# A change to a kernel

A Trainium2 kernel in raw Bass. Each change is traced through the code before it is run; then its result is given, and at the end why.

## The inputs

From the reference program:

~~~python
D_MODEL = 2048
BATCH = 1
SEQ = 512
DEPTH = 1
DEC_BATCH = 8
DEC_SEQ = 1
PAST_LEN = 512
PAGE_SIZE = 128
ATTN_HEADS = 8
ATTN_HEAD_DIM = 128
IDX_HEADS = 16
IDX_HEAD_DIM = 64
TOPK_MAX = 256
Q_BLOCK = 128
RET_HEADS = 8
RET_DK = 128
RET_DV = 128
RET_CHUNK = 128
ROPE_BASE = 10000.0
D_FF = 4 * D_MODEL
EPS = 1e-6
MIX_WIDTH = ATTN_HEADS * ATTN_HEAD_DIM + RET_HEADS * RET_DV
PROJ_SPLITS = (ATTN_HEADS * ATTN_HEAD_DIM, ATTN_HEAD_DIM, ATTN_HEAD_DIM,
               IDX_HEADS * IDX_HEAD_DIM, IDX_HEAD_DIM, IDX_HEADS,
               RET_HEADS * RET_DK, RET_HEADS * RET_DK, RET_HEADS * RET_DV, RET_HEADS * RET_DV)
PROJ_WIDTH = sum(PROJ_SPLITS)
kernel_name = 'dsa_retention_parallel_hybrid_step'
_drawn_inputs = setup_inputs
def setup_inputs(seed: int = 0) -> dict:
    key = jax.random.key(seed)
    ks = jax.random.split(key, 17)
    n_pages = PAST_LEN // PAGE_SIZE
    used = DEC_BATCH * n_pages
    n_pool = used + max(1, used // 4)
    f32 = jnp.float32
    gamma = 1.0 - jnp.exp2(-5.0 - jnp.arange(RET_HEADS, dtype=f32))
    ret_std = jnp.sqrt(1.0 / (1.0 - gamma ** 2)) * (RET_DK ** -0.5)
    page_table = jax.random.permutation(ks[6], n_pool)[:used].reshape(DEC_BATCH, n_pages).astype(jnp.int32)
    return {
        'x_prompt': jax.random.normal(ks[0], (BATCH, SEQ, D_MODEL), f32),
        'x_sample': jax.random.normal(ks[1], (DEC_BATCH, DEC_SEQ, D_MODEL), f32),
        'cache_k': jax.random.normal(ks[2], (n_pool, PAGE_SIZE, ATTN_HEAD_DIM), f32),
        'cache_v': jax.random.normal(ks[3], (n_pool, PAGE_SIZE, ATTN_HEAD_DIM), f32),
        'cache_idx_k': jax.random.normal(ks[4], (n_pool, PAGE_SIZE, IDX_HEAD_DIM), f32),
        'state_ret': jax.random.normal(ks[5], (DEC_BATCH, RET_HEADS, RET_DK, RET_DV), f32) * ret_std[None, :, None, None],
        'page_table': page_table,
        'norm1_g': 1.0 + 0.02 * jax.random.normal(ks[7], (D_MODEL,), f32),
        'w_in': jax.random.normal(ks[8], (D_MODEL, PROJ_WIDTH), f32) * (D_MODEL ** -0.5),
        'idx_k_norm_g': 1.0 + 0.02 * jax.random.normal(ks[9], (IDX_HEAD_DIM,), f32),
        'idx_k_norm_b': 0.02 * jax.random.normal(ks[10], (IDX_HEAD_DIM,), f32),
        'w_out': jax.random.normal(ks[11], (MIX_WIDTH, D_MODEL), f32) * (MIX_WIDTH ** -0.5),
        'norm2_g': 1.0 + 0.02 * jax.random.normal(ks[12], (D_MODEL,), f32),
        'w_up': jax.random.normal(ks[13], (D_MODEL, D_FF), f32) * (D_MODEL ** -0.5),
        'w_down': jax.random.normal(ks[14], (D_FF, D_MODEL), f32) * (D_FF ** -0.5),
        'final_norm_g': 1.0 + 0.02 * jax.random.normal(ks[15], (D_MODEL,), f32),
    }
def setup_inputs(seed=0):
    import zlib
    import numpy as np
    out = dict(_drawn_inputs(seed))
    spreads = {}
    factors = {'norm2_g': 3.364, 'final_norm_g': 2.733}
    for name, (base, spread) in spreads.items():
        noise = np.random.default_rng([zlib.crc32(name.encode()), seed]).standard_normal(out[name].shape)
        drawn = base * np.exp(spread * noise) if base else spread * noise
        out[name] = __import__('jax').numpy.asarray(drawn.astype(out[name].dtype))
    for name, factor in factors.items():
        out[name] = (out[name] * factor).astype(out[name].dtype)
    return out
~~~

## The kernel

This version passes the check below. Parts that the changes do not touch are left out, as marked.

~~~python
from contextlib import ExitStack, contextmanager
import concourse.bass as bass
from concourse import mybir
P = 128
D = 2048
KT = D // P
NP_, NS = 512, 8
T = NP_ + NS
HT = T // 2
QB = NP_ // P
NH = 8
IH, ID = 16, 64
TOPK = 128
PAGES = 4
CL = PAGES * P
CW = CL + 2
DFF = 4 * D
CH = 8
NCHUNK = DFF // (CH * P)
EPS = 1e-6
MASKED = -1e30
TAKEN = -3.0e38
OFF_QA, OFF_KA, OFF_VA, OFF_QI = 0, 1024, 1152, 1280
OFF_KI, OFF_QR, OFF_KR, OFF_VR, OFF_GR = 2304, 2384, 3408, 4432, 5456
KIWI = ID + IH
RING = 4
TILE_QI, TILE_QA, TILE_HEAD, TILE_OUT, TILE_MLP = 3, 11, 19, 51, 67
TAKEN0 = 2
UNITS = 2 * TILE_MLP + NCHUNK * (2 * CH + KT)
F32, F32R, BF16, I32 = mybir.dt.float32, mybir.dt.float32r, mybir.dt.bfloat16, mybir.dt.int32
ALU = mybir.AluOpType
ACT = mybir.ActivationFunctionType
X = mybir.AxisListType.X
def unit_of(tile):
    return 2 * tile
class Chain:
    def __init__(self, eng, sem):
        self.eng, self.sem, self.n, self.at = eng, sem, 0, 0
    def __call__(self, ins):
        ins.then_inc(self.sem, 1)
        self.n += 1
        self.eng.wait_ge(self.sem, self.at + self.n)
    @contextmanager
    def loop(self, count, per):
        at, n = self.at, self.n
        with self.eng.Fori(0, count) as i:
            self.at, self.n = at + i * per, n
            yield i
            assert self.n - n == per, f"{self.n - n} steps in a round, not {per}"
        self.at, self.n = at, n + count * per
def build(nc, x_prompt, x_sample, cache_k, cache_v, cache_idx_k, state_ret, page_table, norm1_g, w_in,
# ... lines 52 to 54 left out
    with ctx:
        BASE = 16512
        def at(name, offset, shape, dt=F32):
            return nc.alloc_sbuf_tensor_at(name, shape, dt, offset=BASE + offset)
        def sem(name):
            return ctx.enter_context(nc.semaphore(name))
        a_hi = at("a_hi", 0, [P, KT, T], F32R)
        a_lo = at("a_lo", 33280, [P, KT, T], F32R)
        w_raw = at("w_raw", 66560, [P, 2, 8, P])
        w_hi = at("w_hi", 74752, [P, RING, 8, P], F32R)
        w_lo = at("w_lo", 91136, [P, RING, 8, P], F32R)
        M0 = 107520
        mix = at("mix", M0, [P, KT, T])
# ... lines 68 to 73 left out
        xr = at("xr", R0, [P, KT, T])
# ... lines 75 to 85 left out
        rq = at("rq", R0, [P, T])
        rk = at("rk", R0 + 2080, [P, T])
        rv = at("rv", R0 + 4160, [P, T])
        rg = at("rg", R0 + 6240, [P, T])
        dh = at("dh", R0 + 8320, [P, NP_])
        ro = at("ro", R0 + 10368, [P, T])
        rs = at("rs", R0 + 12448, [P, NS, P])
# ... lines 93 to 101 left out
        const, ones, gcol, rb, kt, vtok, vs, kit, wi, am, st, pt_i = small.values()
# ... lines 103 to 124 left out
        sd_h = at("sd_h", H0, [P, 1280])
        pt_h = at("pt_h", H0 + 5120, [P, 1280])
        vbd = at("vbd", H0 + 5120, [NS, NS, P])
        ktok = at("ktok", H0 + 10240, [P, QB, P])
        rst = at("rst", H0 + 10240, [P, P])
        ks_tok = at("ks_tok", H0 + 12288, [NS, P])
        vtok_r = at("vtok_r", H0 + 12800, [P, QB, P])
        vs_tok = at("vs_tok", H0 + 14848, [NS, P])
        qc = at("qc", H0 + 15360, [P, NP_])
        t2 = at("t2", H0 + 17408, [P, T])
# ... lines 135 to 147 left out
        G = ctx.enter_context(nc.psum_tensor("product", [P, 4, 512], F32))
        B = ctx.enter_context(nc.psum_tensor("banks", [P, 4, 512], F32))
        def pair(p, rows=P):
            return G[0:rows, 2 * p:2 * p + 2, 0:HT]
        def halves(x):
            return x.rearrange("p (a b) -> p a b", a=2)
        def one(i):
            return bass.ds(i, 1)
        def row(x, i):
            return x[:, one(i), :].rearrange("p o n -> p (o n)")
        QOFF = [0, 128, 384, 768]
        KOFF = [0, 512, 896, 1152]
        xt_dram = nc.dram_tensor("x_transposed", (P, KT * T), F32).ap()
        s_raw = [sem(f"weights_loaded_{u}") for u in range(2)]
        s_hi, s_lo, s_used = sem("weights_hi"), sem("weights_lo"), sem("weights_used")
        s_evac = sem("tile_taken")
# ... lines 164 to 183 left out
                "head_exp", "head_p", "decay_loaded", "state_loaded", "prompt_state_stored",
                "sample_state_stored", "ret_v", "values_diagonal", "ret_squared", "gate_tanh",
                "ret_sqrt", "head_done"))
        (s_t1h, s_t1, s_xb, s_n2, s_n2m, s_n2v, s_n2s, s_rb2, s_t2h, s_t2, s_b, s_nf, s_nfm, s_nfv, s_nfs, s_yt,
         s_yx, s_ye, s_out, s_chain) = (
            sem(n) for n in (
                "mixed_hi", "mixed_lo", "x_back", "sum2", "sum2_spread", "var2", "sqrt2", "rms2_ready", "h2_hi",
                "h2_lo", "hidden_ready", "sumf", "sumf_spread", "varf", "sqrtf", "y_scaled", "y_turned",
                "y_taken", "y_stored", "vector_step"))
        block = ctx.enter_context(nc.Block())
        @block.sync
        def _(sp):
            def load_unit(slot, n, src, cols=P):
                if not isinstance(n, int) or n >= 2:
                    sp.wait_ge(s_lo, n - 1)
                sp.dma_start(w_raw[:, slot, :, 0:cols], src.rearrange("(k p) c -> p k c", p=P)).then_inc(s_raw[slot], 16)
            def rows(w, half, col, cols=P):
                return w[half * 1024:half * 1024 + 1024, bass.ds(col, cols)]
            sp.dma_start(pt_i[:, :], page_table.rearrange("b j -> (b j)")[None, :]).then_inc(s_pt, 16)
# ... lines 203 to 227 left out
                    load_unit(u % 2, unit_of(TILE_QA) + 4 * i + u, rows(w_in, u % 2, OFF_QA + 256 * i + P * (u // 2)))
            with sp.Fori(0, NH) as i:
                for u in range(8):
                    off = (OFF_QR, OFF_KR, OFF_VR, OFF_GR)[u // 2]
                    load_unit(u % 2, unit_of(TILE_HEAD) + 8 * i + u, rows(w_in, u % 2, off + P * i))
                    if u == 2:
                        sp.wait_ge(s_head, i + 1)
                        sp.dma_start(dh[:, :], decay[one(i), :, :].rearrange("a p n -> (a p) n")).then_inc(s_dh, 16)
                        sp.wait_ge(s_rso, 16 * i + 16)
                        sp.dma_start(rs[:, :, :], state_ret[:, one(i), :, :].rearrange("b a d e -> d (b a) e")
                                     ).then_inc(s_rs, 16)
                sp.wait_ge(s_xd, 24 * i + TAKEN0 + 19)
                sp.dma_start(rs_p[0, one(i), :, :].rearrange("a d e -> (a d) e"), rst[:, :]).then_inc(s_rst, 16)
                sp.wait_ge(s_xd, 24 * i + TAKEN0 + 21)
                sp.dma_start(rs_s[:, one(i), :, :].rearrange("b a d e -> d (b a) e"), rs[:, :, :]).then_inc(s_rso, 16)
            with sp.Fori(0, KT // 2) as i:
                for u in range(4):
                    load_unit(u % 2, unit_of(TILE_OUT) + 4 * i + u, rows(w_out, u % 2, 256 * i + P * (u // 2)))
# ... lines 246 to 254 left out
            sp.wait_ge(s_kvo, 64)
            sp.wait_ge(s_rst, 16 * NH + 16)
            sp.wait_ge(s_rso, 16 * NH + 16)
            sp.wait_ge(s_out, 16 * 5)
        @block.gpsimd
        def _(pool):
            def low(n, slot, raw, cols=P):
                pool.wait_ge(s_hi, n + 1)
                pool.wait_ge(s_raw[raw], 16 * (n // 2 + 1) if isinstance(n, int) else 0)
                nc.gpsimd.tensor_tensor(w_lo[:, slot, :, 0:cols], w_raw[:, raw, :, 0:cols],
                                        w_hi[:, slot, :, 0:cols].bitcast(F32), ALU.subtract).then_inc(s_lo, 1)
            for n in range(6):
                low(n, n % RING, n % 2, KIWI if n >= 4 else P)
            with pool.Fori(0, (UNITS - 6) // RING) as i:
                for u in range(RING):
                    n = 6 + 4 * i + u
                    slot, raw = (6 + u) % RING, u % 2
                    pool.wait_ge(s_hi, n + 1)
                    pool.wait_ge(s_raw[raw], 16 * (2 * i + 3 + u // 2 + 1))
                    nc.gpsimd.tensor_tensor(w_lo[:, slot, :, :], w_raw[:, raw, :, :],
                                            w_hi[:, slot, :, :].bitcast(F32), ALU.subtract).then_inc(s_lo, 1)
        @block.tensor
        def _(pe):
            def unit(n, slot, hi, lo, out, first, last, k0=0, cols=P, ready=None, ready_at=0):
                pe.wait_ge(s_lo, n + 1)
                for k in range(8):
                    if ready is not None:
                        pe.wait_ge(ready, ready_at + k0 + k + 1)
                    for part, (w, a) in enumerate(((w_hi, hi), (w_hi, lo), (w_lo, hi))):
                        for half in range(2):
                            last_mm = nc.tensor.matmul(
                                out[:, half, :], w[:, slot, k, 0:cols], a[:, k0 + k, half * HT:(half + 1) * HT],
                                start=(first and k == 0 and part == 0), stop=(last and k == 7 and part == 2))
                return last_mm
            def tile(m, m_static, n, base_unit, cols=P, ready=None, between=None):
                out = pair(m_static % 2)[0:cols]
                if m_static >= 2:
                    pe.wait_ge(s_evac, m - 1)
                a = unit(n, base_unit % RING, a_hi, a_lo, out, True, False, 0, cols, ready)
                a.then_inc(s_used, 1)
                if between:
                    between()
                b = unit(n + 1, (base_unit + 1) % RING, a_hi, a_lo, out, False, True, 8, cols, ready)
                b.then_inc(s_used, 1)
            def turn(out, x, n):
                return nc.tensor.transpose(out, x, ident[0:n, 0:n])
            def mm(out, lhsT, rhs, start=True, stop=True):
                return nc.tensor.matmul(out, lhsT, rhs, start=start, stop=stop, skip_group_check=True)
# ... lines 303 to 417 left out
            last.then_inc(s_so, 1)
            pe.wait_ge(s_head, 1)
            with pe.Fori(0, NH) as i:
                m0, n0 = TILE_HEAD + 4 * i, unit_of(TILE_HEAD) + 8 * i
                e0 = 24 * i
                def head_tile(u, between=None):
                    tile(m0 + u, TILE_HEAD + u, n0 + 2 * u, unit_of(TILE_HEAD) + 2 * u, between=between)
                def fill(e):
                    pe.wait_ge(s_xd, e0 + TAKEN0 + max(e - 3, 0))
                    return e % 4
                head_tile(0)
                pe.wait_ge(s_qc, i + 1)
                for b in range(QB):
                    x = fill(b)
                    mm(B[:, x, 0:P * (b + 1)], qc[:, b * P:(b + 1) * P], kt[:, 0:P * (b + 1)]).then_inc(s_xp, 1)
                head_tile(1)
                pe.wait_ge(s_pn, i + 1)
                for k in range(QB):
                    x = fill(4 + k)
                    for b in range(k, QB):
                        last = turn(B[:, x, (b - k) * P:(b - k + 1) * P],
                                    p_h[:, QOFF[b] + k * P:QOFF[b] + (k + 1) * P], P)
                    last.then_inc(s_xp, 1)
                pe.wait_ge(s_rk, i + 1)
                for k in range(QB):
                    x = fill(8 + k)
                    mm(B[:, x, 0:NP_ - k * P], rk[:, k * P:(k + 1) * P], rq[:, k * P:NP_]).then_inc(s_xp, 1)
                x = fill(12)
                for k in range(QB):
                    last = mm(B[:, x, k * P:NP_], vtok[:, k, :], pt_h[:, KOFF[k]:KOFF[k] + NP_ - k * P],
                              start=(k == 0), stop=(k == QB - 1))
                last.then_inc(s_xp, 1)
                x = fill(13)
                for k in range(QB):
                    last = turn(B[:, x, k * P:(k + 1) * P], rk[:, k * P:(k + 1) * P], P)
                last.then_inc(s_xp, 1)
                turn(B[0:NS, fill(14), 0:P], rk[:, NP_:T], P).then_inc(s_xp, 1)
                head_tile(2)
                pe.wait_ge(s_evac, m0 + 3)
                x = fill(15)
                for k in range(QB):
                    last = turn(B[:, x, k * P:(k + 1) * P], rv[:, k * P:(k + 1) * P], P)
                last.then_inc(s_xp, 1)
                turn(B[0:NS, fill(16), 0:P], rv[:, NP_:T], P).then_inc(s_xp, 1)
                x = fill(17)
                pe.wait_ge(s_xd, e0 + TAKEN0 + 16)
                for k in range(QB):
                    last = mm(B[:, x, k * P:NP_], vtok_r[:, k, :], sd_h[:, KOFF[k]:KOFF[k] + NP_ - k * P],
                              start=(k == 0), stop=(k == QB - 1))
                last.then_inc(s_xp, 1)
                x = fill(18)
                for k in range(QB):
                    last = mm(B[:, x, 0:P], ktok[:, k, :], vtok_r[:, k, :], start=(k == 0), stop=(k == QB - 1))
                last.then_inc(s_xp, 1)
                pe.wait_ge(s_vbd, i + 1)
                for j in range(2):
                    x = fill(19 + j)
                    mm(B[:, x, :], ks_tok[:, :], vbd[:, 4 * j:4 * j + 4, :]).then_inc(s_xp, 1)
                def sample_output():
                    x = fill(21)
                    pe.wait_ge(s_xd, e0 + TAKEN0 + 21)
                    for b in range(NS):
                        last = mm(B[:, x, b:b + 1], rs[:, b, :], rq[:, NP_ + b:NP_ + b + 1])
                    last.then_inc(s_xp, 1)
                head_tile(3, between=sample_output)
                pe.wait_ge(s_sq, 2 * i + 2)
                for half in range(2):
                    mm(B[:, fill(22 + half), 0:HT], ones[:, :], rv[:, half * HT:(half + 1) * HT]).then_inc(s_xp, 1)
            with pe.Fori(0, KT // 2) as i:
                for u in range(2):
                    tile(TILE_OUT + 2 * i + u, TILE_OUT + u, unit_of(TILE_OUT) + 4 * i + 2 * u,
                         unit_of(TILE_OUT) + 2 * u, ready=s_t1)
            pe.wait_ge(s_n2, KT + 1)
            for half in range(2):
                last = mm(B[:, half, 0:HT], ones[:, :], ssum[:, half * HT:(half + 1) * HT])
            last.then_inc(s_n2m, 1)
            with pe.Fori(0, NCHUNK) as c:
                m0, n0 = TILE_MLP + 24 * c, unit_of(TILE_MLP) + 32 * c
# ... lines 496 to 521 left out
        def _(act):
            def high(n, slot, raw, cols=P, first=False):
                act.wait_ge(s_raw[raw], 16 * (n // 2 + 1) if isinstance(n, int) else n)
                if not first:
                    act.wait_ge(s_used, n - 3)
                nc.scalar.copy(w_hi[:, slot, :, 0:cols], w_raw[:, raw, :, 0:cols]).then_inc(s_hi, 1)
            def high_at(base, four_i, u):
                act.wait_ge(s_raw[u % 2], 8 * four_i + 16 * ((base + u) // 2 + 1))
                act.wait_ge(s_used, four_i + base + u - 3)
                nc.scalar.copy(w_hi[:, (base + u) % RING, :, :], w_raw[:, u % 2, :, :]).then_inc(s_hi, 1)
            def act_fn(out, in_, fn, **kw):
                return nc.scalar.activation(out, in_, fn, **kw)
# ... lines 534 to 598 left out
            for b in range(NS):
# ... lines 600 to 602 left out
                nc.scalar.copy(kt_b[:, b % 2, 0:CL], B[:, b % 2, :])
                nc.scalar.copy(kt_b[:, b % 2, CL:CL + 1], kt[:, NP_ + b:NP_ + b + 1]).then_inc(s_ak, 1)
            act.wait_ge(s_nms, 1)
            act_fn(p_s[:, :], p_s[:, :], ACT.Exp, bias=st[0:64, 42:43], accum_out=st[0:64, 43:44]).then_inc(s_exps, 1)
            with act.Fori(0, NH) as i:
                base, i8 = unit_of(TILE_HEAD) + 2, 8 * i
                def swap(m, done):
                    act.wait_ge(s_used, 2 * m + 2)
                    p = m_pair
                    nc.scalar.copy(t2[0:64, :].rearrange("p (a b) -> p a b", a=2), G[64:128, 2 * p:2 * p + 2, 0:HT])
                    nc.scalar.copy(t2[64:128, :].rearrange("p (a b) -> p a b", a=2), G[0:64, 2 * p:2 * p + 2, 0:HT]
                                   ).then_inc(s_swap, 1)
                high_at(base, i8, 0)
                high_at(base, i8, 1)
                act.wait_ge(s_head, i + 1)
                m_pair = TILE_HEAD % 2
                swap(TILE_HEAD + 4 * i, 0)
                for b in range(QB):
                    act.wait_ge(s_nm, 4 * i + b + 1)
                    n = slice(QOFF[b], QOFF[b] + P * (b + 1))
                    act_fn(p_h[:, n], p_h[:, n], ACT.Exp, bias=st[:, 25 + b:26 + b],
                           accum_out=st[:, 29 + b:30 + b]).then_inc(s_exp, 1)
                high_at(base, i8, 2)
                high_at(base, i8, 3)
                act.wait_ge(s_rq, i + 1)
                m_pair = (TILE_HEAD + 1) % 2
                swap(TILE_HEAD + 1 + 4 * i, 1)
                high_at(base, i8, 4)
                high_at(base, i8, 5)
                act.wait_ge(s_xd, 24 * i + TAKEN0 + 18)
                act_fn(rv[:, 0:NP_], ro[:, 0:NP_], ACT.Square).then_inc(s_sq, 1)
                high_at(base, i8, 6)
                high_at(base, i8, 7)
                act.wait_ge(s_xd, 24 * i + TAKEN0 + 22)
                act_fn(rv[:, NP_:T], ro[:, NP_:T], ACT.Square).then_inc(s_sq, 1)
                act.wait_ge(s_evac, TILE_HEAD + 4 * i + 4)
                act_fn(t2[:, :], rg[:, :], ACT.Tanh, scale=0.5).then_inc(s_th, 1)
                act.wait_ge(s_xd, 24 * i + TAKEN0 + 24)
                act_fn(rk[:, :], rv[:, :], ACT.Sqrt).then_inc(s_hs, 1)
            act.wait_ge(s_head, NH + 1)
            act.dma_start(xr[:, :, :].rearrange("p k t -> p (k t)"), xt_dram).then_inc(s_xb, 16)
            act.wait_ge(s_used, unit_of(TILE_OUT))
            for k in range(KT):
                nc.scalar.copy(a_hi[:, k, :], mix[:, k, :]).then_inc(s_t1h, 1)
            with act.Fori(0, KT // 2) as i:
                for u in range(4):
                    high_at(unit_of(TILE_OUT) + 2, 4 * i, u)
            act.wait_ge(s_evac, TILE_MLP)
            for k in range(KT):
                act_fn(a_hi[:, k, :], xr[:, k, :], ACT.Identity, scale=g2[:, k:k + 1]).then_inc(s_t2h, 1)
            act.wait_ge(s_n2v, 1)
            act_fn(ny[:, :], nv[:, :], ACT.Sqrt).then_inc(s_n2s, 1)
            first = unit_of(TILE_MLP) + 2
            with act.Fori(0, (UNITS - first) // 4) as i:
                for u in range(4):
                    high_at(first, 4 * i, u)
            for u in range((UNITS - first) % 4):
                high_at(first, (UNITS - first) // 4 * 4, u)
            act.wait_ge(s_nfv, 1)
            act_fn(ny[:, :], nv[:, :], ACT.Sqrt).then_inc(s_nfs, 1)
            for q in range(4):
                act.wait_ge(s_yx, 4 * q + 4)
# ... lines 665 to 672 left out
        def _(dve):
            v = nc.vector
            step = Chain(dve, s_chain)
            def newton(y, var, t):
                step(v.reciprocal(y, y))
                step(v.tensor_tensor(t, var, y, ALU.mult))
                step(v.tensor_tensor(t, t, y, ALU.mult))
                step(v.tensor_scalar(t, t, -0.5, 1.5, ALU.mult, ALU.add))
                step(v.tensor_tensor(y, y, t, ALU.mult))
# ... lines 682 to 706 left out
            def scaled(out, m, p, rows_=P):
                dve.wait_ge(s_used, 2 * m + 2)
                v.tensor_tensor(out, pair(p, rows_), halves(rb[0:rows_, :]), ALU.mult).then_inc(s_evac, 1)
# ... lines 710 to 729 left out
            def spread(x):
                return x.unsqueeze(2).to_broadcast([P, 5, ID])
            def per_column(x):
                return x.unsqueeze(1).to_broadcast([P, 5, ID])
# ... lines 734 to 803 left out
                def take(scores, n_rows):
                    for _ in range(TOPK // 8 // 4):
                        m8 = st[0:n_rows, 48:56]
                        step(v.max(m8, scores))
                        v.tensor_copy(st[:, 65:66], st[:, 64:65])
                        step(v.match_replace(scores, m8, scores, TAKEN))
                        v.tensor_copy(st[:, 65:66], st[:, 64:65])
# ... lines 811 to 839 left out
            with step.loop(NH, 12) as i:
                m0, e0 = TILE_HEAD + 4 * i, 24 * i
                def full(e):
                    dve.wait_ge(s_xp, e0 + e + 1)
                    return e % 4
                def rotate(out, m, p, s_out, nth, c):
                    dve.wait_ge(s_used, 2 * m + 2)
                    dve.wait_ge(s_swap, 2 * i + nth)
                    v.scalar_tensor_tensor(out=halves(out), in0=pair(p), scalar=c, in1=halves(cs[:, 0, :]),
                                           op0=ALU.mult, op1=ALU.mult)
                    v.scalar_tensor_tensor(out=t2[:, :], in0=t2[:, :], scalar=c, in1=cs[:, 1, :],
                                           op0=ALU.mult, op1=ALU.mult).then_inc(s_evac, 1)
                    dve.wait_ge(s_evac, m + 1)
                    v.tensor_tensor(out, out, t2[:, :], ALU.add).then_inc(s_out, 1)
                v.tensor_copy(st[:, 37:41], zeta[:, :, one(i)].rearrange("p k o -> p (k o)"))
                step(v.tensor_copy(st[:, 41:42], gamma[:, one(i)]))
                v.tensor_copy(qc[:, :], row(qa, i)[:, 0:NP_]).then_inc(s_qc, 1)
                rotate(rq[:, :], m0, TILE_HEAD % 2, s_rq, 1, 1.0)
                for b in range(QB):
                    n = slice(QOFF[b], QOFF[b] + P * (b + 1))
                    x = full(b)
                    v.scalar_tensor_tensor(out=p_h[:, n], in0=B[:, x, 0:P * (b + 1)], scalar=scale,
                                           in1=cmask if b == 0 else am[:, b - 1, 0:P * (b + 1)],
                                           op0=ALU.mult, op1=ALU.add).then_inc(s_xd, 1)
                    dve.wait_ge(s_xd, e0 + TAKEN0 + b + 1)
                    v.tensor_reduce(st[:, 25 + b:26 + b], p_h[:, n], X, ALU.max, negate=True).then_inc(s_nm, 1)
                for b in range(QB):
                    n = slice(QOFF[b], QOFF[b] + P * (b + 1))
                    dve.wait_ge(s_exp, 4 * i + b + 1)
                    step(v.reciprocal(st[:, 33 + b:34 + b], st[:, 29 + b:30 + b]))
                    last = v.tensor_scalar(p_h[:, n], p_h[:, n], st[:, 33 + b:34 + b], None, ALU.mult)
                last.then_inc(s_pn, 1)
                rotate(rk[:, :], m0 + 1, (TILE_HEAD + 1) % 2, s_rk, 2, P ** -0.5)
                for k in range(QB):
                    n = NP_ - k * P
                    v.tensor_copy(pt_h[:, KOFF[k]:KOFF[k] + n], B[:, full(4 + k), 0:n]).then_inc(s_xd, 1)
                dve.wait_ge(s_dh, 16 * i + 16)
                for k in range(QB):
                    n = NP_ - k * P
                    v.tensor_tensor(sd_h[:, KOFF[k]:KOFF[k] + n], B[:, full(8 + k), 0:n], dh[:, 0:n], ALU.mult
                                    ).then_inc(s_xd, 1)
                v.tensor_copy(row(mix, i)[:, 0:NP_], B[:, full(12), :]).then_inc(s_xd, 1)
                dve.wait_ge(s_rst, 16 * i + 16)
                v.tensor_tensor(ktok[:, :, :], B[:, full(13), :].rearrange("p (k d) -> p k d", d=P),
                                st[:, 37:41].unsqueeze(2).to_broadcast([P, QB, P]), ALU.mult).then_inc(s_xd, 1)
                v.tensor_copy(ks_tok[:, :], B[0:NS, full(14), 0:P]).then_inc(s_xd, 1)
                scaled(halves(rv[:, :]), m0 + 2, TILE_HEAD % 2)
                v.tensor_copy(vtok_r[:, :, :], B[:, full(15), :].rearrange("p (k d) -> p k d", d=P)).then_inc(s_xd, 1)
                v.tensor_copy(vs_tok[:, :], B[0:NS, full(16), 0:P]).then_inc(s_xd, 1)
                dve.wait_ge(s_xd, e0 + TAKEN0 + 17)
                v.tensor_tensor(vbd[:, :, :], vs_tok[:, :].unsqueeze(1).to_broadcast([NS, NS, P]),
                                ident[0:NS, 0:NS].unsqueeze(2).to_broadcast([NS, NS, P]), ALU.mult).then_inc(s_vbd, 1)
                v.tensor_copy(ro[:, 0:NP_], B[:, full(17), :]).then_inc(s_xd, 1)
                v.tensor_copy(rst[:, :], B[:, full(18), 0:P]).then_inc(s_xd, 1)
                dve.wait_ge(s_rs, 16 * i + 16)
                for j in range(2):
                    r4 = rs[:, 4 * j:4 * j + 4, :]
                    v.scalar_tensor_tensor(out=r4, in0=r4, scalar=st[:, 41:42],
                                           in1=B[:, full(19 + j), :].rearrange("p (b e) -> p b e", e=P),
                                           op0=ALU.mult, op1=ALU.add).then_inc(s_xd, 1)
                v.tensor_copy(ro[:, NP_:T], B[:, full(21), 0:NS]).then_inc(s_xd, 1)
                dve.wait_ge(s_used, 2 * (m0 + 3) + 2)
                v.tensor_tensor(halves(rg[:, :]), pair((TILE_HEAD + 1) % 2), halves(rb[:, :]), ALU.mult
                                ).then_inc(s_evac, 1)
                dve.wait_ge(s_evac, m0 + 4)
                for half in range(2):
                    v.tensor_scalar(rv[:, half * HT:(half + 1) * HT], B[:, full(22 + half), 0:HT], 1.0 / P, EPS,
                                    ALU.mult, ALU.add).then_inc(s_xd, 1)
                dve.wait_ge(s_th, i + 1)
                step(v.scalar_tensor_tensor(out=rg[:, :], in0=t2[:, :], scalar=1.0, in1=rg[:, :],
                                            op0=ALU.add, op1=ALU.mult))
                dve.wait_ge(s_hs, i + 1)
                newton(rk[:, :], rv[:, :], rq[:, :])
                step(v.tensor_tensor(rk[:, :], rk[:, :], ro[:, :], ALU.mult))
                v.scalar_tensor_tensor(out=row(mix, i + NH), in0=rk[:, :], scalar=0.5, in1=rg[:, :],
                                       op0=ALU.mult, op1=ALU.mult).then_inc(s_head, 1)
            for k in range(KT):
                dve.wait_ge(s_t1h, k + 1)
                v.tensor_tensor(a_lo[:, k, :], mix[:, k, :], a_hi[:, k, :].bitcast(F32), ALU.subtract
                                ).then_inc(s_t1, 1)
            v.memset(ssum[:, :], 0.0).then_inc(s_n2, 1)
            dve.wait_ge(s_xb, 16)
            with step.loop(KT // 2, 2) as i:
                for u in range(2):
                    t = 2 * i + u
                    m = TILE_OUT + t
                    dve.wait_ge(s_used, 2 * m + 2)
                    xt = row(xr, t)
                    v.tensor_tensor(halves(xt), pair((TILE_OUT + u) % 2), halves(xt), ALU.add).then_inc(s_evac, 1)
# ... lines 929 to 932 left out
            def inverse_rms(s_m, s_v, s_s, between=None):
                dve.wait_ge(s_m, 1)
                v.tensor_scalar(halves(nv[:, :]), B[:, 0:2, 0:HT], 1.0 / D, EPS, ALU.mult, ALU.add).then_inc(s_v, 1)
                if between:
                    between()
                dve.wait_ge(s_s, 1)
                newton(ny[:, :], nv[:, :], u1[:, :])
                step(v.tensor_copy(rb[:, :], ny[:, :]))
            def split_h2():
                for k in range(KT):
                    dve.wait_ge(s_t2h, k + 1)
                    v.scalar_tensor_tensor(out=a_lo[:, k, :], in0=xr[:, k, :], scalar=g2[:, k:k + 1],
                                           in1=a_hi[:, k, :].bitcast(F32), op0=ALU.mult, op1=ALU.subtract
                                           ).then_inc(s_t2, 1)
# ... lines 947 to 982 left out
_INS = ['x_prompt', 'x_sample', 'cache_k', 'cache_v', 'cache_idx_k', 'state_ret', 'page_table', 'norm1_g', 'w_in',
        'idx_k_norm_g', 'idx_k_norm_b', 'w_out', 'norm2_g', 'w_up', 'w_down', 'final_norm_g']
_OUTS = [(1, 512, 2048), (8, 1, 2048), (1, 512, 128), (1, 512, 128), (1, 512, 64), (1, 8, 128, 128),
# ... lines 986 to 1006 left out
def kernel(**inputs):
# ... lines 1008 to 1017 left out
    for name, a in arrays.items():
        args.append(nc.dram_tensor(name, a.shape, _mybir.dt.from_np(a.dtype), kind="ExternalInput").ap())
    for i, shape in enumerate(_OUTS):
        args.append(nc.dram_tensor(f"out_{i}_dram", shape, _mybir.dt.float32, kind="ExternalOutput").ap())
# ... lines 1022 to 1025 left out
~~~

## The check

Each version is built for the chip and then run in the instruction-level simulator with its race detector on. The run must end, and the outputs must be finite and agree with the reference within bounds. A version can fail by a data race, a semaphore race, a deadlock, NaN or inf, wrong values, a read of memory that it has not written, or a refusal by the build. The simulator fills memory that was never written with NaN and refuses most reads of bytes that still belong to an earlier tile.

## Change 1, to the kernel above

~~~diff
--- before.py
+++ after.py
@@ -184,10 +184,10 @@
                 "head_exp", "head_p", "decay_loaded", "state_loaded", "prompt_state_stored",
                 "sample_state_stored", "ret_v", "values_diagonal", "ret_squared", "gate_tanh",
                 "ret_sqrt", "head_done"))
-        (s_t1h, s_t1, s_xb, s_n2, s_n2m, s_n2v, s_n2s, s_rb2, s_t2h, s_t2, s_b, s_nf, s_nfm, s_nfv, s_nfs, s_yt,
+        (s_t1h, s_t1p, s_t1, s_xb, s_n2, s_n2m, s_n2v, s_n2s, s_rb2, s_t2h, s_t2, s_b, s_nf, s_nfm, s_nfv, s_nfs, s_yt,
          s_yx, s_ye, s_out, s_chain) = (
             sem(n) for n in (
-                "mixed_hi", "mixed_lo", "x_back", "sum2", "sum2_spread", "var2", "sqrt2", "rms2_ready", "h2_hi",
+                "mixed_hi", "mixed_lo_pool", "mixed_lo", "x_back", "sum2", "sum2_spread", "var2", "sqrt2", "rms2_ready", "h2_hi",
                 "h2_lo", "hidden_ready", "sumf", "sumf_spread", "varf", "sqrtf", "y_scaled", "y_turned",
                 "y_taken", "y_stored", "vector_step"))
         block = ctx.enter_context(nc.Block())
@@ -228,7 +228,7 @@
                     load_unit(u % 2, unit_of(TILE_QA) + 4 * i + u, rows(w_in, u % 2, OFF_QA + 256 * i + P * (u // 2)))
             with sp.Fori(0, NH) as i:
                 for u in range(8):
-                    off = (OFF_QR, OFF_KR, OFF_VR, OFF_GR)[u // 2]
+                    off = (OFF_VR, OFF_QR, OFF_KR, OFF_GR)[u // 2]
                     load_unit(u % 2, unit_of(TILE_HEAD) + 8 * i + u, rows(w_in, u % 2, off + P * i))
                     if u == 2:
                         sp.wait_ge(s_head, i + 1)
@@ -236,10 +236,6 @@
                         sp.wait_ge(s_rso, 16 * i + 16)
                         sp.dma_start(rs[:, :, :], state_ret[:, one(i), :, :].rearrange("b a d e -> d (b a) e")
                                      ).then_inc(s_rs, 16)
-                sp.wait_ge(s_xd, 24 * i + TAKEN0 + 19)
-                sp.dma_start(rs_p[0, one(i), :, :].rearrange("a d e -> (a d) e"), rst[:, :]).then_inc(s_rst, 16)
-                sp.wait_ge(s_xd, 24 * i + TAKEN0 + 21)
-                sp.dma_start(rs_s[:, one(i), :, :].rearrange("b a d e -> d (b a) e"), rs[:, :, :]).then_inc(s_rso, 16)
             with sp.Fori(0, KT // 2) as i:
                 for u in range(4):
                     load_unit(u % 2, unit_of(TILE_OUT) + 4 * i + u, rows(w_out, u % 2, 256 * i + P * (u // 2)))
@@ -265,21 +261,30 @@
                                         w_hi[:, slot, :, 0:cols].bitcast(F32), ALU.subtract).then_inc(s_lo, 1)
             for n in range(6):
                 low(n, n % RING, n % 2, KIWI if n >= 4 else P)
-            with pool.Fori(0, (UNITS - 6) // RING) as i:
-                for u in range(RING):
-                    n = 6 + 4 * i + u
-                    slot, raw = (6 + u) % RING, u % 2
-                    pool.wait_ge(s_hi, n + 1)
-                    pool.wait_ge(s_raw[raw], 16 * (2 * i + 3 + u // 2 + 1))
-                    nc.gpsimd.tensor_tensor(w_lo[:, slot, :, :], w_raw[:, raw, :, :],
-                                            w_hi[:, slot, :, :].bitcast(F32), ALU.subtract).then_inc(s_lo, 1)
+            def low_units(first, last):
+                with pool.Fori(0, (last - first) // RING) as i:
+                    for u in range(RING):
+                        slot, raw = (first + u) % RING, u % 2
+                        pool.wait_ge(s_hi, first + 4 * i + u + 1)
+                        pool.wait_ge(s_raw[raw], 16 * (2 * i + (first + u) // 2 + 1))
+                        nc.gpsimd.tensor_tensor(w_lo[:, slot, :, :], w_raw[:, raw, :, :],
+                                                w_hi[:, slot, :, :].bitcast(F32), ALU.subtract).then_inc(s_lo, 1)
+            low_units(6, unit_of(TILE_OUT) + 4)
+            for k in range(NH):
+                pool.wait_ge(s_t1h, k + 1)
+                nc.gpsimd.tensor_tensor(a_lo[:, k, :], mix[:, k, :], a_hi[:, k, :].bitcast(F32), ALU.subtract
+                                        ).then_inc(s_t1p, 1)
+            low_units(unit_of(TILE_OUT) + 4, UNITS)
         @block.tensor
         def _(pe):
             def unit(n, slot, hi, lo, out, first, last, k0=0, cols=P, ready=None, ready_at=0):
                 pe.wait_ge(s_lo, n + 1)
                 for k in range(8):
                     if ready is not None:
-                        pe.wait_ge(ready, ready_at + k0 + k + 1)
+                        if ready is s_t1:
+                            pe.wait_ge(*((s_t1p, k0 + k + 1) if k0 + k < NH else (s_t1, k0 + k + 1 - NH)))
+                        else:
+                            pe.wait_ge(ready, ready_at + k0 + k + 1)
                     for part, (w, a) in enumerate(((w_hi, hi), (w_hi, lo), (w_lo, hi))):
                         for half in range(2):
                             last_mm = nc.tensor.matmul(
@@ -425,64 +430,66 @@
                 def fill(e):
                     pe.wait_ge(s_xd, e0 + TAKEN0 + max(e - 3, 0))
                     return e % 4
+                def values_and_scores():
+                    pe.wait_ge(s_evac, m0 + 1)
+                    x = fill(0)
+                    for k in range(QB):
+                        last = turn(B[:, x, k * P:(k + 1) * P], rv[:, k * P:(k + 1) * P], P)
+                    last.then_inc(s_xp, 1)
+                    turn(B[0:NS, fill(1), 0:P], rv[:, NP_:T], P).then_inc(s_xp, 1)
+                    pe.wait_ge(s_qc, i + 1)
+                    for b in range(QB):
+                        mm(B[:, fill(2 + b), 0:P * (b + 1)], qc[:, b * P:(b + 1) * P], kt[:, 0:P * (b + 1)]
+                           ).then_inc(s_xp, 1)
+                def output_and_decay():
+                    x = fill(10)
+                    pe.wait_ge(s_xd, e0 + TAKEN0 + 10)
+                    for k in range(QB):
+                        last = mm(B[:, x, k * P:NP_], vtok[:, k, :], pt_h[:, KOFF[k]:KOFF[k] + NP_ - k * P],
+                                  start=(k == 0), stop=(k == QB - 1))
+                    last.then_inc(s_xp, 1)
+                    pe.wait_ge(s_rk, i + 1)
+                    for k in range(QB):
+                        mm(B[:, fill(11 + k), 0:NP_ - k * P], rk[:, k * P:(k + 1) * P], rq[:, k * P:NP_]
+                           ).then_inc(s_xp, 1)
+                    x = fill(15)
+                    for k in range(QB):
+                        last = turn(B[:, x, k * P:(k + 1) * P], rk[:, k * P:(k + 1) * P], P)
+                    last.then_inc(s_xp, 1)
+                    turn(B[0:NS, fill(16), 0:P], rk[:, NP_:T], P).then_inc(s_xp, 1)
                 head_tile(0)
-                pe.wait_ge(s_qc, i + 1)
-                for b in range(QB):
-                    x = fill(b)
-                    mm(B[:, x, 0:P * (b + 1)], qc[:, b * P:(b + 1) * P], kt[:, 0:P * (b + 1)]).then_inc(s_xp, 1)
-                head_tile(1)
+                head_tile(1, between=values_and_scores)
+                head_tile(2)
                 pe.wait_ge(s_pn, i + 1)
                 for k in range(QB):
-                    x = fill(4 + k)
+                    x = fill(6 + k)
                     for b in range(k, QB):
                         last = turn(B[:, x, (b - k) * P:(b - k + 1) * P],
                                     p_h[:, QOFF[b] + k * P:QOFF[b] + (k + 1) * P], P)
                     last.then_inc(s_xp, 1)
-                pe.wait_ge(s_rk, i + 1)
-                for k in range(QB):
-                    x = fill(8 + k)
-                    mm(B[:, x, 0:NP_ - k * P], rk[:, k * P:(k + 1) * P], rq[:, k * P:NP_]).then_inc(s_xp, 1)
-                x = fill(12)
-                for k in range(QB):
-                    last = mm(B[:, x, k * P:NP_], vtok[:, k, :], pt_h[:, KOFF[k]:KOFF[k] + NP_ - k * P],
-                              start=(k == 0), stop=(k == QB - 1))
-                last.then_inc(s_xp, 1)
-                x = fill(13)
-                for k in range(QB):
-                    last = turn(B[:, x, k * P:(k + 1) * P], rk[:, k * P:(k + 1) * P], P)
-                last.then_inc(s_xp, 1)
-                turn(B[0:NS, fill(14), 0:P], rk[:, NP_:T], P).then_inc(s_xp, 1)
-                head_tile(2)
-                pe.wait_ge(s_evac, m0 + 3)
-                x = fill(15)
-                for k in range(QB):
-                    last = turn(B[:, x, k * P:(k + 1) * P], rv[:, k * P:(k + 1) * P], P)
-                last.then_inc(s_xp, 1)
-                turn(B[0:NS, fill(16), 0:P], rv[:, NP_:T], P).then_inc(s_xp, 1)
-                x = fill(17)
-                pe.wait_ge(s_xd, e0 + TAKEN0 + 16)
+                head_tile(3, between=output_and_decay)
+                pe.wait_ge(s_vbd, i + 1)
+                for j in range(2):
+                    x = fill(17 + j)
+                    pe.wait_ge(s_xd, e0 + TAKEN0 + 17)
+                    mm(B[:, x, :], ks_tok[:, :], vbd[:, 4 * j:4 * j + 4, :]).then_inc(s_xp, 1)
+                x = fill(19)
                 for k in range(QB):
                     last = mm(B[:, x, k * P:NP_], vtok_r[:, k, :], sd_h[:, KOFF[k]:KOFF[k] + NP_ - k * P],
                               start=(k == 0), stop=(k == QB - 1))
                 last.then_inc(s_xp, 1)
-                x = fill(18)
+                x = fill(20)
                 for k in range(QB):
                     last = mm(B[:, x, 0:P], ktok[:, k, :], vtok_r[:, k, :], start=(k == 0), stop=(k == QB - 1))
                 last.then_inc(s_xp, 1)
-                pe.wait_ge(s_vbd, i + 1)
-                for j in range(2):
-                    x = fill(19 + j)
-                    mm(B[:, x, :], ks_tok[:, :], vbd[:, 4 * j:4 * j + 4, :]).then_inc(s_xp, 1)
-                def sample_output():
-                    x = fill(21)
-                    pe.wait_ge(s_xd, e0 + TAKEN0 + 21)
-                    for b in range(NS):
-                        last = mm(B[:, x, b:b + 1], rs[:, b, :], rq[:, NP_ + b:NP_ + b + 1])
-                    last.then_inc(s_xp, 1)
-                head_tile(3, between=sample_output)
-                pe.wait_ge(s_sq, 2 * i + 2)
-                for half in range(2):
-                    mm(B[:, fill(22 + half), 0:HT], ones[:, :], rv[:, half * HT:(half + 1) * HT]).then_inc(s_xp, 1)
+                x = fill(21)
+                pe.wait_ge(s_xd, e0 + TAKEN0 + 19)
+                for b in range(NS):
+                    last = mm(B[:, x, b:b + 1], rs[:, b, :], rq[:, NP_ + b:NP_ + b + 1])
+                last.then_inc(s_xp, 1)
+                for n, cols in enumerate((slice(0, NP_), slice(NP_, T))):
+                    pe.wait_ge(s_sq, 2 * i + 1 + n)
+                    mm(B[:, fill(22 + n), 0:cols.stop - cols.start], ones[:, :], rv[:, cols]).then_inc(s_xp, 1)
             with pe.Fori(0, KT // 2) as i:
                 for u in range(2):
                     tile(TILE_OUT + 2 * i + u, TILE_OUT + u, unit_of(TILE_OUT) + 4 * i + 2 * u,
@@ -604,8 +611,10 @@
                 nc.scalar.copy(kt_b[:, b % 2, CL:CL + 1], kt[:, NP_ + b:NP_ + b + 1]).then_inc(s_ak, 1)
             act.wait_ge(s_nms, 1)
             act_fn(p_s[:, :], p_s[:, :], ACT.Exp, bias=st[0:64, 42:43], accum_out=st[0:64, 43:44]).then_inc(s_exps, 1)
+            for u in range(2):
+                high_at(unit_of(TILE_HEAD) + 2, 0, u)
             with act.Fori(0, NH) as i:
-                base, i8 = unit_of(TILE_HEAD) + 2, 8 * i
+                base, i8 = unit_of(TILE_HEAD) + 4, 8 * i
                 def swap(m, done):
                     act.wait_ge(s_used, 2 * m + 2)
                     p = m_pair
@@ -614,9 +623,6 @@
                                    ).then_inc(s_swap, 1)
                 high_at(base, i8, 0)
                 high_at(base, i8, 1)
-                act.wait_ge(s_head, i + 1)
-                m_pair = TILE_HEAD % 2
-                swap(TILE_HEAD + 4 * i, 0)
                 for b in range(QB):
                     act.wait_ge(s_nm, 4 * i + b + 1)
                     n = slice(QOFF[b], QOFF[b] + P * (b + 1))
@@ -624,40 +630,43 @@
                            accum_out=st[:, 29 + b:30 + b]).then_inc(s_exp, 1)
                 high_at(base, i8, 2)
                 high_at(base, i8, 3)
-                act.wait_ge(s_rq, i + 1)
                 m_pair = (TILE_HEAD + 1) % 2
-                swap(TILE_HEAD + 1 + 4 * i, 1)
+                swap(TILE_HEAD + 1 + 4 * i, 0)
                 high_at(base, i8, 4)
                 high_at(base, i8, 5)
-                act.wait_ge(s_xd, 24 * i + TAKEN0 + 18)
-                act_fn(rv[:, 0:NP_], ro[:, 0:NP_], ACT.Square).then_inc(s_sq, 1)
+                act.wait_ge(s_rq, i + 1)
+                m_pair = (TILE_HEAD + 2) % 2
+                swap(TILE_HEAD + 2 + 4 * i, 1)
                 high_at(base, i8, 6)
                 high_at(base, i8, 7)
+                act.wait_ge(s_evac, TILE_HEAD + 4 * i + 4)
+                act_fn(t2[:, :], rg[:, :], ACT.Tanh, scale=0.5).then_inc(s_th, 1)
+                act.wait_ge(s_xd, 24 * i + TAKEN0 + 20)
+                act_fn(rv[:, 0:NP_], ro[:, 0:NP_], ACT.Square).then_inc(s_sq, 1)
                 act.wait_ge(s_xd, 24 * i + TAKEN0 + 22)
                 act_fn(rv[:, NP_:T], ro[:, NP_:T], ACT.Square).then_inc(s_sq, 1)
-                act.wait_ge(s_evac, TILE_HEAD + 4 * i + 4)
-                act_fn(t2[:, :], rg[:, :], ACT.Tanh, scale=0.5).then_inc(s_th, 1)
+                act.dma_start(rs_p[0, one(i), :, :].rearrange("a d e -> (a d) e"), rst[:, :]).then_inc(s_rst, 16)
+                act.dma_start(rs_s[:, one(i), :, :].rearrange("b a d e -> d (b a) e"), rs[:, :, :]).then_inc(s_rso, 16)
                 act.wait_ge(s_xd, 24 * i + TAKEN0 + 24)
                 act_fn(rk[:, :], rv[:, :], ACT.Sqrt).then_inc(s_hs, 1)
-            act.wait_ge(s_head, NH + 1)
-            act.dma_start(xr[:, :, :].rearrange("p k t -> p (k t)"), xt_dram).then_inc(s_xb, 16)
             act.wait_ge(s_used, unit_of(TILE_OUT))
             for k in range(KT):
+                if k == KT - 1:
+                    act.wait_ge(s_head, NH + 1)
                 nc.scalar.copy(a_hi[:, k, :], mix[:, k, :]).then_inc(s_t1h, 1)
+            act.dma_start(xr[:, :, :].rearrange("p k t -> p (k t)"), xt_dram).then_inc(s_xb, 16)
             with act.Fori(0, KT // 2) as i:
                 for u in range(4):
-                    high_at(unit_of(TILE_OUT) + 2, 4 * i, u)
+                    high_at(unit_of(TILE_OUT) + 4, 4 * i, u)
             act.wait_ge(s_evac, TILE_MLP)
             for k in range(KT):
                 act_fn(a_hi[:, k, :], xr[:, k, :], ACT.Identity, scale=g2[:, k:k + 1]).then_inc(s_t2h, 1)
             act.wait_ge(s_n2v, 1)
             act_fn(ny[:, :], nv[:, :], ACT.Sqrt).then_inc(s_n2s, 1)
-            first = unit_of(TILE_MLP) + 2
+            first = unit_of(TILE_MLP) + 4
             with act.Fori(0, (UNITS - first) // 4) as i:
                 for u in range(4):
                     high_at(first, 4 * i, u)
-            for u in range((UNITS - first) % 4):
-                high_at(first, (UNITS - first) // 4 * 4, u)
             act.wait_ge(s_nfv, 1)
             act_fn(ny[:, :], nv[:, :], ACT.Sqrt).then_inc(s_nfs, 1)
             for q in range(4):
@@ -854,14 +863,16 @@
                 v.tensor_copy(st[:, 37:41], zeta[:, :, one(i)].rearrange("p k o -> p (k o)"))
                 step(v.tensor_copy(st[:, 41:42], gamma[:, one(i)]))
                 v.tensor_copy(qc[:, :], row(qa, i)[:, 0:NP_]).then_inc(s_qc, 1)
-                rotate(rq[:, :], m0, TILE_HEAD % 2, s_rq, 1, 1.0)
+                scaled(halves(rv[:, :]), m0, TILE_HEAD % 2)
+                v.tensor_copy(vtok_r[:, :, :], B[:, full(0), :].rearrange("p (k d) -> p k d", d=P)).then_inc(s_xd, 1)
+                v.tensor_copy(vs_tok[:, :], B[0:NS, full(1), 0:P]).then_inc(s_xd, 1)
                 for b in range(QB):
                     n = slice(QOFF[b], QOFF[b] + P * (b + 1))
-                    x = full(b)
+                    x = full(2 + b)
                     v.scalar_tensor_tensor(out=p_h[:, n], in0=B[:, x, 0:P * (b + 1)], scalar=scale,
                                            in1=cmask if b == 0 else am[:, b - 1, 0:P * (b + 1)],
                                            op0=ALU.mult, op1=ALU.add).then_inc(s_xd, 1)
-                    dve.wait_ge(s_xd, e0 + TAKEN0 + b + 1)
+                    dve.wait_ge(s_xd, e0 + TAKEN0 + b + 3)
                     v.tensor_reduce(st[:, 25 + b:26 + b], p_h[:, n], X, ALU.max, negate=True).then_inc(s_nm, 1)
                 for b in range(QB):
                     n = slice(QOFF[b], QOFF[b] + P * (b + 1))
@@ -869,41 +880,35 @@
                     step(v.reciprocal(st[:, 33 + b:34 + b], st[:, 29 + b:30 + b]))
                     last = v.tensor_scalar(p_h[:, n], p_h[:, n], st[:, 33 + b:34 + b], None, ALU.mult)
                 last.then_inc(s_pn, 1)
-                rotate(rk[:, :], m0 + 1, (TILE_HEAD + 1) % 2, s_rk, 2, P ** -0.5)
+                rotate(rq[:, :], m0 + 1, (TILE_HEAD + 1) % 2, s_rq, 1, 1.0)
                 for k in range(QB):
                     n = NP_ - k * P
-                    v.tensor_copy(pt_h[:, KOFF[k]:KOFF[k] + n], B[:, full(4 + k), 0:n]).then_inc(s_xd, 1)
+                    v.tensor_copy(pt_h[:, KOFF[k]:KOFF[k] + n], B[:, full(6 + k), 0:n]).then_inc(s_xd, 1)
+                rotate(rk[:, :], m0 + 2, TILE_HEAD % 2, s_rk, 2, P ** -0.5)
+                v.tensor_copy(row(mix, i)[:, 0:NP_], B[:, full(10), :]).then_inc(s_xd, 1)
                 dve.wait_ge(s_dh, 16 * i + 16)
                 for k in range(QB):
                     n = NP_ - k * P
-                    v.tensor_tensor(sd_h[:, KOFF[k]:KOFF[k] + n], B[:, full(8 + k), 0:n], dh[:, 0:n], ALU.mult
+                    v.tensor_tensor(sd_h[:, KOFF[k]:KOFF[k] + n], B[:, full(11 + k), 0:n], dh[:, 0:n], ALU.mult
                                     ).then_inc(s_xd, 1)
-                v.tensor_copy(row(mix, i)[:, 0:NP_], B[:, full(12), :]).then_inc(s_xd, 1)
                 dve.wait_ge(s_rst, 16 * i + 16)
-                v.tensor_tensor(ktok[:, :, :], B[:, full(13), :].rearrange("p (k d) -> p k d", d=P),
+                v.tensor_tensor(ktok[:, :, :], B[:, full(15), :].rearrange("p (k d) -> p k d", d=P),
                                 st[:, 37:41].unsqueeze(2).to_broadcast([P, QB, P]), ALU.mult).then_inc(s_xd, 1)
-                v.tensor_copy(ks_tok[:, :], B[0:NS, full(14), 0:P]).then_inc(s_xd, 1)
-                scaled(halves(rv[:, :]), m0 + 2, TILE_HEAD % 2)
-                v.tensor_copy(vtok_r[:, :, :], B[:, full(15), :].rearrange("p (k d) -> p k d", d=P)).then_inc(s_xd, 1)
-                v.tensor_copy(vs_tok[:, :], B[0:NS, full(16), 0:P]).then_inc(s_xd, 1)
-                dve.wait_ge(s_xd, e0 + TAKEN0 + 17)
+                v.tensor_copy(ks_tok[:, :], B[0:NS, full(16), 0:P]).then_inc(s_xd, 1)
                 v.tensor_tensor(vbd[:, :, :], vs_tok[:, :].unsqueeze(1).to_broadcast([NS, NS, P]),
                                 ident[0:NS, 0:NS].unsqueeze(2).to_broadcast([NS, NS, P]), ALU.mult).then_inc(s_vbd, 1)
-                v.tensor_copy(ro[:, 0:NP_], B[:, full(17), :]).then_inc(s_xd, 1)
-                v.tensor_copy(rst[:, :], B[:, full(18), 0:P]).then_inc(s_xd, 1)
+                scaled(halves(rg[:, :]), m0 + 3, (TILE_HEAD + 1) % 2)
                 dve.wait_ge(s_rs, 16 * i + 16)
                 for j in range(2):
                     r4 = rs[:, 4 * j:4 * j + 4, :]
                     v.scalar_tensor_tensor(out=r4, in0=r4, scalar=st[:, 41:42],
-                                           in1=B[:, full(19 + j), :].rearrange("p (b e) -> p b e", e=P),
+                                           in1=B[:, full(17 + j), :].rearrange("p (b e) -> p b e", e=P),
                                            op0=ALU.mult, op1=ALU.add).then_inc(s_xd, 1)
+                v.tensor_copy(ro[:, 0:NP_], B[:, full(19), :]).then_inc(s_xd, 1)
+                v.tensor_copy(rst[:, :], B[:, full(20), 0:P]).then_inc(s_xd, 1)
                 v.tensor_copy(ro[:, NP_:T], B[:, full(21), 0:NS]).then_inc(s_xd, 1)
-                dve.wait_ge(s_used, 2 * (m0 + 3) + 2)
-                v.tensor_tensor(halves(rg[:, :]), pair((TILE_HEAD + 1) % 2), halves(rb[:, :]), ALU.mult
-                                ).then_inc(s_evac, 1)
-                dve.wait_ge(s_evac, m0 + 4)
-                for half in range(2):
-                    v.tensor_scalar(rv[:, half * HT:(half + 1) * HT], B[:, full(22 + half), 0:HT], 1.0 / P, EPS,
+                for n, cols in enumerate((slice(0, NP_), slice(NP_, T))):
+                    v.tensor_scalar(rv[:, cols], B[:, full(22 + n), 0:cols.stop - cols.start], 1.0 / P, EPS,
                                     ALU.mult, ALU.add).then_inc(s_xd, 1)
                 dve.wait_ge(s_th, i + 1)
                 step(v.scalar_tensor_tensor(out=rg[:, :], in0=t2[:, :], scalar=1.0, in1=rg[:, :],
@@ -913,7 +918,7 @@
                 step(v.tensor_tensor(rk[:, :], rk[:, :], ro[:, :], ALU.mult))
                 v.scalar_tensor_tensor(out=row(mix, i + NH), in0=rk[:, :], scalar=0.5, in1=rg[:, :],
                                        op0=ALU.mult, op1=ALU.mult).then_inc(s_head, 1)
-            for k in range(KT):
+            for k in range(NH, KT):
                 dve.wait_ge(s_t1h, k + 1)
                 v.tensor_tensor(a_lo[:, k, :], mix[:, k, :], a_hi[:, k, :].bitcast(F32), ALU.subtract
                                 ).then_inc(s_t1, 1)
~~~

### Trace

1. Hunks in order.
- Semaphore `s_t1p` ("mixed_lo_pool") is added.
- SP: the head weights are loaded in the order VR, QR, KR, GR. The stores of `rst` and `rs` leave SP; `sp.wait_ge(s_head, i + 1)` at `u == 2` stays.
- Pool: `low_units` is split at `unit_of(TILE_OUT) + 4`, with eight `a_lo` subtractions between.
- PE: `unit` waits on `s_t1p` or `s_t1`. Events 0 to 23 on the banks of `B` are renumbered: values 0-1, scores 2-5, turned probabilities 6-9, attention output 10, decay 11-14, keys 15-16, sample state 17-18, retention output 19, prompt state 20, sample output 21, sums 22-23.
- ACT: two extra `high_at` calls before the head loop, and `base` rises from `+ 2` to `+ 4`. The swaps, Tanh and Squares move, the two stores arrive, the start wait on `s_head` goes, and the tail `high_at` bases rise too.
- DVE: the head body follows the new event order, some waits go, and the final `a_lo` loop starts at `NH`.

2. PE against DVE events. Does `fill(e)` free the right bank? It needs `s_xd >= e0 + 2 + e - 3`, which is the take of event e-4, the previous user of bank `e % 4`. The DVE takes are in the order 0-1, 2-5, 6-9, 10, 11-14, 15-16, 17-18, 19, 20, 21, 22-23, the same order in which PE fills them. Twenty-four a round matches `e0 = 24 * i`. That closes.

3. Removed `dve.wait_ge(s_xd, e0 + TAKEN0 + 17)` before `vbd`. Is `vs_tok` complete? It is take 1, the second. The score loop later waits for `e0 + TAKEN0 + b + 3`, up to 6 takes, so it is complete before `vbd`. `vbd` overlays `pt_h`, which PE reads in event 10; `full(16)` precedes the `vbd` write, and PE completes its matmuls in order. Closed.

4. Values. `scaled(halves(rv[:, :]), m0, TILE_HEAD % 2)` reads pair 1, since 19 % 2 = 1, and tile `m0` writes pair 1. PE turns `rv` after `pe.wait_ge(s_evac, m0 + 1)`. Closed.

5. `t2` without ACT's start wait on `s_head`. The first swap of a head waits `s_used >= 2 * (m0 + 1) + 2`. That tile's second unit comes after `values_and_scores`, which waits for `s_evac >= m0 + 1`, an increment DVE makes after the previous head's `t2` read (`step` waited) in its program. Closed.

6. Weight units on ACT. `unit_of(TILE_HEAD)` = 38. The old loop had base 40, so head i treated units 40 + 8i to 47 + 8i, with 38 and 39 treated earlier. The new code treats 40 and 41 before the loop, and head i treats 42 + 8i to 49 + 8i. Coverage is contiguous. Do these units arrive in time?

7. Pre-loop: unit 41 is head 0, `u = 3` on SP. SP issues it after `sp.wait_ge(s_head, 1)`, and ACT asks for it after the sample Exp. The end of the sample phase supplies that first increment (PE also waits `s_head` 1 before heads); ACT's Exp is already issued. No other sample work on ACT stands behind the Exp, so nothing blocks there.

8. Head 0 on ACT.
- `high_at(42, 0, 0)` and `(…, 1)`: units 42, 43, which are head 0 `u = 4, 5`.
- After the four Exps, units 44, 45 (`u = 6, 7`).
- After the first swap, units 46, 47: head 1 `u = 0, 1`.
- After the second swap, units 48, 49: head 1 `u = 2, 3`.
For unit 49 the wait is `s_raw[1] >= 8*0 + 16*((42 + 7)//2 + 1)` = 16 * 25 = 400. Odd units 1 to 47 are 24 loads, giving 384. So the load of unit 49 itself is required.

9. When does SP load unit 49? In its trip i = 1 SP issues `u = 0, 1, 2` (46, 47, 48), then `if u == 2: sp.wait_ge(s_head, i + 1)`, that is `s_head >= 2`, and only then the `dh` and `rs` loads and `u = 3`. Does `s_head` reach 2 before head 0 ends? PE's wait for 1 before the heads and ACT's final wait for `NH + 1` show one increment before the loop and one per head. The one for head 0 is on the last instruction of the DVE round, the write of `row(mix, i + NH)`.

10. What does that DVE instruction need? DVE first stands at `dve.wait_ge(s_th, i + 1)` = 1, and later at `dve.wait_ge(s_hs, i + 1)`. The printed increment of `s_th` is ACT's `act_fn(t2[:, :], rg[:, :], ACT.Tanh, scale=0.5)`, which the new ACT body places after `high_at(base, i8, 7)`. The Squares and Sqrt stand there too, and PE's event 22 waits for `s_sq >= 1`.
So ACT waits for SP's load of unit 49, SP waits for `s_head` 2, DVE waits for ACT's Tanh, and the Tanh stands behind ACT's wait. The cycle is closed.

11. Could anything break it? Only loads of slot 1 raise `s_raw[1]`, and unit 49 is the next one in SP's order. The old body's last unit in head 0 was 47, head 1 `u = 1`, ahead of SP's wait, so the old code had no such cycle. The new lookahead of four units crosses the wait at `u == 2`. The sequencer holds ACT at its wait; the Trainium skill's PSUM page gives ScalarE a strict FIFO queue, so the Tanh cannot pass the wait.

12. Is ACT certain to arrive there? Units 46 to 48 need `s_used` 43 to 45, which PE gives by running units 42 to 44, whose lows come from Pool after ACT's highs. Head 0 `u = 4` is unit 42, run before `pe.wait_ge(s_pn, 1)`. Units 44 and 45 belong to `head_tile(3)`; unit 44 runs after the turns of event 9, which DVE takes after `rotate(rq…)`, served by the first swap. The second swap waits for `s_used` of tile 21, 44, and `s_rq` 1, both available. Unit 48's load wants `s_lo >= 47`, so low of unit 46, already split. ACT thus reaches unit 49 and stops.

13. Other places. Stores on ACT wait for `24 * i + TAKEN0 + 22`, covering takes up to 21, so `rst` and both halves of `rs` are written. The `ktok` write waits `s_rst` 16i + 16, so the overlay with `rst` is held. Pool's split starts at unit 106: (106 - 6) = 100 units, 25 rounds; raw and slot parity hold. The tail hunks are never reached.

14. Weighing. No race or bad value was found in head 0 ahead of the stop, and the cycle among ACT, SP and DVE is met on every schedule, in head 0. Left-out lines may hold the first `s_head` increment, but the printed waits fix its count at one. The forecast is a hang.

Verdict before the run: it deadlocks (chance of passing: 4 in 100).

### Result

The version deadlocked.

~~~text
DeadlockException: Deadlock detected!
simulate(): machine quiescent with 6 timeline(s) still parked — deadlock:
  Core 0: SP waits for DVE, DVE waits for PE, PE waits for ACT, ACT waits for SP.
  The program has branches, so an instruction said to be still to come may never run.
  Core 0: SP is stuck at I-5529 (FusedRegOps, just before kernel.py:235): head_done (Sem180) is 1 and must be >= 2. DVE I-5088 (TensorScalarPtr, kernel.py:919) would add 1, but comes 20 instructions after I-5043, where DVE is stuck.
  Core 0: DVE is stuck at I-5043 (TensorScalarPtr, kernel.py:911): head_bank_full (Sem166) is 22 and must be >= 23. PE I-2238 (Matmult, kernel.py:305) adds 1 on each pass of its loop, and PE is stuck in that loop at I-2618; 23 more instructions would add to it.
  Core 0: PE is stuck at I-2618 (EventSemaphore, just before kernel.py:307): ret_squared (Sem177) is 0 and must be >= 1. ACT I-4027 (Activation, kernel.py:540) would add 1, but comes 5 instructions after I-4015, where ACT is stuck; 1 more instruction would add to it.
  Core 0: ACT is stuck at I-4015 (RegisterAlu, just before kernel.py:538): weights_loaded_1 (Sem101) is 384 and must be >= 400. SP I-525 (DMACopy, kernel.py:199) adds 16 on each pass of its loop, and SP is stuck in that loop at I-5529; 9 more instructions would add to it.
  Core 0: PL is stuck at I-807 (EventSemaphore, just before kernel.py:270): weights_hi (Sem102) is 49 and must be >= 50. ACT I-3937 (TensorCopy, kernel.py:538) adds 1 on each pass of its loop, and ACT is stuck in that loop at I-4015; 15 more instructions would add to it.
~~~

## Trying a fix

Steps 9 and 10 found this cycle. SP stands at head_done 1 of 2 before the `dh` load, so weights_loaded_1 stays 384 below ACT's 400; ret_squared stays 0, PE stops, and DVE waits at head_bank_full 22. Unit 49's load must precede SP's wait.

~~~diff
--- before.py
+++ after.py
@@ -231,5 +231,5 @@
                     off = (OFF_VR, OFF_QR, OFF_KR, OFF_GR)[u // 2]
                     load_unit(u % 2, unit_of(TILE_HEAD) + 8 * i + u, rows(w_in, u % 2, off + P * i))
-                    if u == 2:
+                    if u == 3:
                         sp.wait_ge(s_head, i + 1)
                         sp.dma_start(dh[:, :], decay[one(i), :, :].rearrange("a p n -> (a p) n")).then_inc(s_dh, 16)
~~~

ACT in head i needs loads only through head i + 1, `u = 3`, now issued before the wait. That load needs only `s_lo`, which is free of the head's end, and `dh` and `rs` keep their guards. The last head needs units 102 to 105, which have no such wait in printed code. Risks are the first full run of the tail, the `xr` load over `rs` without a wait on `s_rso`, and left-out MLP loads. Chance of passing: 82 in 100.

The patched version passed the check.

The run confirms that the cycle is gone and that heads and tail finish in the simulator; the patched version was not run on a chip. The patch cures the fault. The `dh` and `rs` loads now queue behind one more weight load. The forecast's `xr` risk did not come true in the check: that load overwrites `rs` after its store without a wait on `s_rso`, and the patched version passed. Same-ring order protects bytes whose packets share a ring, and both DMAs are issued by ACT; a wait before the load would order the two as well.

## Why change 1 failed

Each engine runs its own stream in order, so a load that ACT needs before it gives a head's last signals must not stand behind SP's wait for the end of that head. The rule comes from the code. Before change 1 `base` ended in `+ 2`: head 0 asked for units 40 to 47, all loaded ahead of the wait. A chip would likely hang too (not run); the Trainium skill on debugging hangs names unsatisfiable semaphore waits as a cause.

The trace in hindsight. The forecast of a hang was right. Steps 8 and 9 decided it, with the part of step 10 that places ACT's signals behind the wait.

Step 10 is false in "DVE first stands at `dve.wait_ge(s_th, i + 1)`". The `full(22 + n)` takes come earlier in the DVE body, so DVE stops at the first of them, and PE is a link through `s_sq`. Step 14's "cycle among ACT, SP and DVE" leaves PE out for the same reason, although step 10 does mention PE's `s_sq` wait.

Steps 7 and 14 rested on left-out lines for the first `s_head` increment; the printed `head_done` of 1 settles it. The failing run did not reach the later heads or the tail. The patched version did, and the check found nothing against the closures in step 13 there, though it tested no hunk alone.

To carry over. When one engine's weight lookahead grows, compute the furthest unit it requests before it gives the signals that the end of a round needs, and check that the loader issues that unit before its own wait for the end of that round.
